# A change to a kernel

A Trainium2 kernel in raw Bass. Each change is traced through the code before it is run; then its result is given, and at the end why.

## The inputs

From the reference program:

~~~python
D_MODEL = 1024
BATCH = 1
SEQ = 512
DEPTH = 1
GRID_W = 64
CTX_LEN = 256
N_MOD = 6
DIFF_HEADS = 4
DIFF_DH = 64
DIFF_VD = 2 * DIFF_DH
ATTN_WIDTH = DIFF_HEADS * DIFF_VD
HY_WIDTH = D_MODEL - ATTN_WIDTH
HY_ORDER = 2
HY_DIRS = 2
HY_EMB_DIM = 33
HY_BANDS = (HY_EMB_DIM - 1) // 2
HY_FILTER_ORDER = 64
HY_DECAY_TARGET = 1e-2
HY_FAST_DECAY_PCT = 0.3
HY_SLOW_DECAY_PCT = 1.5
Q_COLS = DIFF_HEADS * 2 * DIFF_DH
K_COLS = Q_COLS
V_COLS = ATTN_WIDTH
HY_COLS = (HY_ORDER + 1) * HY_WIDTH
IN_COLS = Q_COLS + K_COLS + V_COLS + HY_COLS
MIX_WIDTH = ATTN_WIDTH + HY_WIDTH
D_FF = 2816
SHORT_CONV = 3
ROPE_BASE = 10000.0
QBLOCK = 128
EPS = 1e-6
F32 = jnp.float32
MEM_LEN = 256
MIX_WIDTH_2 = D_MODEL
HGRN_WIDTH = MIX_WIDTH_2 // 2
MLSTM_WIDTH = MIX_WIDTH_2 - HGRN_WIDTH
HGRN_HEADS = 4
HGRN_HEAD_DIM = HGRN_WIDTH // HGRN_HEADS
MLSTM_HEADS = 4
MLSTM_HEAD_DIM = MLSTM_WIDTH // MLSTM_HEADS
CONV_WIDTH = 5
XATTN_HEADS = 4
XATTN_HEAD_DIM = D_MODEL // XATTN_HEADS
CHUNK = 64
def setup_inputs(seed=0):
    out = dict(first_inputs(seed))
    for name, value in second_inputs(seed + 1).items():
        if name != "x":
            out[name + "_2"] = value
    return out
def setup_inputs(seed=0):
    import zlib
    import numpy as np
    out = dict(_drawn_inputs(seed))
    spreads = {}
    factors = {'norm_mix': 8.0,
     'norm_ffn': 8.0,
     'lam_q1': 8.0,
     'lam_k1': 8.0,
     'lam_q2': 3.715,
     'lam_k2': 24.747,
     'subln': 8.0,
     'hy_conv_b': 8.0,
     'hy_freq': 8.0,
     'hy_norm': 8.0,
     'ffn_conv_b': 8.0,
     'norm_xattn_2': 8.0,
     'norm_mem_2': 7.825,
     'hgrn_norm_2': 2.779,
     'mlstm_conv_b_2': 8.0,
     'mlstm_norm_2': 3.15,
     'norm_mlp_2': 6.518}
    for name, (base, spread) in spreads.items():
        noise = np.random.default_rng([zlib.crc32(name.encode()), seed]).standard_normal(out[name].shape)
        drawn = base * np.exp(spread * noise) if base else spread * noise
        out[name] = __import__('jax').numpy.asarray(drawn.astype(out[name].dtype))
    for name, factor in factors.items():
        out[name] = (out[name] * factor).astype(out[name].dtype)
    return out
~~~

## The kernel

This version passes the check below. Parts that the changes do not touch are left out, as marked.

~~~python
import math
from contextlib import ExitStack
import concourse.bass as bass
from concourse import mybir
import numpy as np
F32 = mybir.dt.float32
I32 = mybir.dt.int32
ALU = mybir.AluOpType
ACT = mybir.ActivationFunctionType
AX = mybir.AxisListType.X
P = 128
D = 1024
L = 512
# ... lines 14 to 16 left out
NT = L // P
# ... lines 18 to 173 left out
    j += [f"out3_{m}" for m in range(KD)]
    j += ["norm_mlp"]
    for q in range(MQ):
        j += [f"mup_{n}" for n in range(MH * q, MH * q + MH)]
        j += [f"mdown_{n}" for n in range(KD * q, KD * q + KD)]
    j += ["norm_fin"]
    return {n: i for i, n in enumerate(j)}
def level_group(n, m):
    m -= n % 3 == 0
    return 3 * n + m if 0 <= m < 3 else None
def hgrn_groups():
    out = []
    for hp in range(2):
        hs = (2 * hp, 2 * hp + 1)
        out.append([f"lv_{h}_0" for h in hs])
        for bs in LEVELS:
            out.append([f"lv_{h}_{bs}" for h in hs])
        out.append([f"lv_{h}_256" for h in hs] + [f"lv_{h}_512_{n}" for h in hs for n in range(2)])
    return out
def slab_plan():
    s = [(f"mod", n, f"mods_{n // 2}") for n in range(4)]
    s += [("k", 0, "kct_1"), ("q", 0, "q_3"), ("v", 0, f"v_{V_ORDER[-1]}")]
    s += [("hy", n, f"hy_{4 * n + 3}") for n in range(3)]
    s += [("mod", n, f"mod_{n}") for n in range(8, 12)]
    s += [("out", n, f"out_{4 * n + 3}") for n in range(2)]
    for half in range(2):
        a = FFH[0] // 2 * half
        s += [("up", n, f"up_{4 * n + 3}") for n in range(a, a + FFH[half] // 2)]
        s += [("down", n, f"down_{2 * n + 1}") for n in range(4 * half, 4 * half + 4)]
    s += [(f"in2", n, f"{k}_3") for n, k in enumerate(["hq", "ff", "fb"] + PROJECTIONS)]
    s += [("out2", n, f"out2_{4 * n + 3}") for n in range(2)]
    s += [("xk", n, f"xkt_{n}_1") for n in range(2)] + [("xv", n, f"xv_{n}_1") for n in range(2)]
    s += [("xq", n, f"xq_{4 * n + 3}") for n in range(2)]
    s += [("xo", n, f"out3_{4 * n + 3}") for n in range(2)]
    for q in range(MQ):
        s += [(kind, n, f"{kind}_{4 * n + 3}") for kind in ("mup", "mdown") for n in (2 * q, 2 * q + 1)]
    return {(k, n): (i, last) for i, (k, n, last) in enumerate(s)}, [x for x in s]
SPLIT_KINDS = ("k", "v", "q", "out", "up", "down", "out2", "xk", "xv", "xq", "xo", "mup", "mdown")
LOW_TILES = {("out2", 1): 70, ("xk", 0): 32, ("xk", 1): 70, ("xv", 0): 40}
FB_SPLIT = 1
HI_SPLIT = 5
OWN_KEYS = 6
GAINED_LOW = {2: (0, 1), 3: (2,), 5: (3, 4), 6: (5, 6)}
MID_TILES = {0: range(0, 4), 2: range(4, 8)}
IN2_SPLIT = 6
HIGH_HOMES = {1: (32, 40), 3: (54, 74), 4: (58, 70), 5: (54, 50)}
def split_plan(slab_list):
    return {k: i for i, k in enumerate([(k, n) for k, n, _ in slab_list
                                        if k in SPLIT_KINDS or (k == "in2" and n < IN2_SPLIT) or (k, n) == ("hy", 0)])}
def operand_plan():
    rest = [(n, k) for n in ("hx1", "hc", "mix", "ffn", "xg", "hx", "mix2", "mem", "xa", "ao", "mlp") for k in range(KD)]
    return {k: i for i, k in enumerate(rest)}
def norm_plan():
    n = [("norm_x", KD), ("norm_ctx", KD)]
    n += [(f"norm_o_{h}", 1) for h in range(HEADS)]
    n += [("norm_hy", HC)]
    n += [("norm_ffn", KD), ("norm_mix2", KD), ("norm_mid", KD)]
    n += [(f"norm_ho_{h}", 1) for h in range(HEADS)]
    n += [("norm_mem", KD), ("norm_xa", KD), ("norm_mlp", KD), ("norm_fin", KD)]
    out, at = {}, 0
    for name, k in n:
        out[name] = (at, k)
        at += 0 if name == "norm_mlp" else k
    return out
def high_part(v):
    bits = np.ascontiguousarray(v, np.float32).view(np.uint32).astype(np.uint64)
    bits = (bits + 0x7FF + ((bits >> 12) & 1)) & 0xFFFFF000
    return bits.astype(np.uint32).view(np.float32)
def transform_tables():
    def turns(a, b, parts):
        return math.pi * (np.outer(a, b) % (2 * parts)) / parts
    f32 = np.float32
    taps = np.concatenate([np.arange(0, L, 2), np.arange(1, L, 2)])
    half = 2 * np.arange(L // 2) + 1
    odd = np.concatenate([half, 2 * L - half])
    arg = turns(taps, half, 2 * L)
    dft_k = np.concatenate([np.cos(arg), -np.sin(arg)], axis=1).astype(f32)
    arg = turns(2 * np.arange(L // 2) - (L - 1), odd, 4 * L)
    dft_z = np.concatenate([np.cos(arg), -np.sin(arg)], axis=1).astype(f32)
    dft_z_hi = high_part(dft_z)
# ... lines 254 to 260 stand in the diff
    slabs, slab_list = slab_plan()
    norms = norm_plan()
    split_no = split_plan(slab_list)
    operand_no = operand_plan()
    NJ = len(jobs)
    gate_rows = nc.dram_tensor("gate_rows", (64, L), F32).ap()
    x_rest = nc.dram_tensor("x_rest", (P, KD, L), F32).ap()
    with ExitStack() as ctx:
        def sb(name, shape, dt=F32):
            return ctx.enter_context(nc.sbuf_tensor(name, shape, dt))
        sems = {}
        def sem(name):
            if name not in sems:
                sems[name] = ctx.enter_context(nc.semaphore(name))
            return sems[name]
        R32 = mybir.dt.float32r
        W = sb("weight_slots", [P, 2, 4096])
        W_lo = nc.alloc_sbuf_tensor_at("weight_slots_lo", [P, 2, 4096], R32, offset=nc.sbuf_base - 4 * 2 * 4096)
        TILES = 84
        GAP, GAP_AT = 16, 78
        arena = sb("arena", [P, TILES * 512 + GAP])
        arena_at = nc.sbuf_base - 4 * (TILES * 512 + GAP)
        par = sb("params", [P, NPAR])
        con = sb("consts", [P, NCON])
        ones = sb("ones", [P, P])
        hy_par = sb("hy_par", [P, 4])
        silu = sb("silu_c", [P, KD, 38])
        masks = nc.alloc_sbuf_tensor_at("level_masks", [P, len(LEVELS), P], mybir.dt.uint8, offset=nc.sbuf_base - 4 * 32 * KD)
        pick = sb("pick_rows", [P, 8])
        mod = sb("mod", [P, 48, 2])
        gain_x = sb("gain_x", [P, KD])
        gain_c = sb("gain_c", [P, KD])
        gain_f = sb("gain_f", [P, KD])
        gain_mix2 = sb("gain_mix2", [P, KD])
        subln = sb("subln_scaled", [P, 1])
        lam = sb("lam", [P, 4])
        stat = sb("softmax_stats", [P, 2, 16])
        refs = sb("hgrn_refs", [P, 4, 16])
        eps = sb("eps", [P, 1])
        neg_taps = sb("neg_taps", [P, NT + 1])
        pool_note = sb("pool_note", [P, 1])
        mod_note = sb("mod_note", [P, 1])
        rstd = sb("rstd", [P, 512])
        PS = [ctx.enter_context(nc.psum_tensor(f"bank{b}", [P, 512], F32)) for b in range(8)]
        def word_of(a):
            return 512 * a + (GAP if a >= GAP_AT else 0)
        def tiles(a, n):
            return arena[:, word_of(a):word_of(a) + 512 * n].rearrange("p (a b) -> p a b", b=512)
        def parts(name, a, n):
            return nc.alloc_sbuf_tensor_at(name, [P, n, 512], R32, offset=arena_at + 4 * word_of(a))[:]
        def tile(a):
            return arena[:, word_of(a):word_of(a) + 512]
        def words(a, n):
            return arena[:, word_of(a):word_of(a) + n]
        def pc(name, i=0, n=1):
            a = PCOL[name][0] + i
            return par[:, a:a + n]
        def cc(name):
            a, b = CCOL[name]
            return con[:, a:b]
        ident = cc("ident")
        Kdft = tiles(62, 4)
        Bdft = words(56, 8 * 256).rearrange("p (f t) -> p f t", f=8)
        folded = words(12, 4 * 512).rearrange("p (c d t) -> p c d t", c=HC, d=2)
        ctxT = words(66, KD * CTX).rearrange("p (k t) -> p k t", k=KD)
        Kre = [tiles(16 + 9 * o, 4) for o in range(2)]
        Kim = [tiles(20 + 9 * o, 4) for o in range(2)]
        u = tiles(34, 12)
        Psum_f = [tiles(34, 4), tiles(42, 4)]
        Diff_f = [tiles(38, 4), tiles(52, 4)]
        raw = tiles(34, 4)
        rot_a, rot_b = [tile(38), tile(39)], [tile(42), tile(43)]
        mod_ring = [tile(a) for a in (40, 41, 44, 45)]
        mod_acc = mod_row = [tile(24), tile(33)]
        w4 = words(46, 2048)
        kall = words(46, HEADS * KEYS).rearrange("p (m t) -> p m t", m=HEADS)
        qT = tiles(52, 4)
        hc = words(52, KD * CTX).rearrange("p (k t) -> p k t", k=KD)
        delta = words(56, 2048)
        delta_row = words(25, 2048)[0:1, :]
# ... lines 341 to 416 left out
        tri = words(40, 2 * P).rearrange("p (d t) -> p d t", d=2)
        ceiling = tile(40)[:, 2 * P:4 * P].rearrange("p (d t) -> p d t", d=2)
# ... lines 419 to 505 left out
        def _(sp):
# ... lines 507 to 518 left out
            load(neg_taps[:], tables["neg_taps"], "neg_taps")
# ... lines 520 to 541 left out
            load(Kdft, tables["dft_k"].rearrange("(t p) f -> p t f", p=P), "dft_k")
# ... lines 543 to 562 left out
            load(Bdft, tables["idft_y"].rearrange("(f p) t -> p f t", p=P), "idft")
# ... lines 564 to 641 left out
        def _(pe):
# ... lines 643 to 827 left out
            loaded(pe, "dft_k")
# ... lines 829 to 932 left out
            for o in range(2):
# ... lines 934 to 947 left out
                loaded(pe, "dft_z")
                loaded(pe, "dft_z_lo")
# ... lines 950 to 963 left out
                loaded(pe, "idft")
# ... lines 965 to 1364 left out
        def _(act):
# ... lines 1366 to 1444 left out
            loaded(act, "neg_taps")
            def decays(o):
                for i in range(8 * o, 8 * o + 8):
# ... lines 1448 to 1457 left out
                    no_first_tap = {"bias": neg_taps[:, NT:NT + 1]} if (t, d) == (0, 1) else {}
                    A(dec[i % 2], delta[:, 512 * (2 * o + d):512 * (2 * o + d) + 512], ACT.Exp,
                      scale=neg_taps[:, t:t + 1], **no_first_tap).then_inc(sem("dec_ready"), 1)
# ... lines 1461 to 2794 left out
                            dve.wait_ge(sem("relu2"), m + 1 + MH * q)
                            dve.wait_ge(sem("sq_hi"), m + 1 + MH * q)
                            V.tensor_tensor(sq_lo[:, m, :], rsq[m % 2], sq_hi[:, m, :].bitcast(F32), ALU.subtract).then_inc(sem("sq_lo"), 1)
                    else:
                        for m in range(4 * (n - 2) + 1, 4 * (n - 2) + 4):
                            part_out(q, m)
            def part_out(q, m):
                j = j0 + MH + m
                dve.wait_ge(psum_full, j + 1 + 16 * q)
                V.tensor_tensor(xb[:, m, :], PS[j % 8][:], xb[:, m, :], ALU.add).then_inc(psum_free[j % 8], 1)
            with dve.Fori(0, MQ - 1) as q:
                mlp_part(q, False)
            mlp_part(MQ - 1, True)
            for m in range(KD):
                evicted(dve, f"mdown_{KD * (MQ - 1) + m}")
            normalise("norm_fin", lambda k: xb[:, k, :], lambda k: pc("norm_final_2", k), lambda k: hx[:, k, :])
        @block.gpsimd
        def _(pool):
            G = nc.gpsimd
            G.memset(eps[:], EPS)
            G.memset(ones[:], 1.0).then_inc(sem("ones_ready"), 1)
            def load(dst, src, name):
                pool.dma_start(dst, src).then_inc(sem("ld_" + name), 16)
            def add_square(name, k, width=L):
                i = sq_at[name, k]
                acc = tile(norm_acc[name])[:, 0:width]
                pool.wait_ge(sq_ready, i + 1)
                if k > 1:
                    pool.wait_ge(sq_added, sq_count[sq_at[name, k - 1]])
                G.tensor_tensor(acc, acc, sq[i % 2][:, 0:width], ALU.add).then_inc(sq_added, 1)
            def add_squares(name, width=L):
                for k in range(1, norms[name][1] - 1 + (name in ONE_SUM)):
                    add_square(name, k, width)
            add_squares("norm_ctx", CTX)
            done(pool, "KOim_1_1")
            for i in range(KD * len(SUMMED_MODS)):
                s, k = divmod(i, KD)
                s += SUMMED_MODS[0]
                if i >= 4:
                    pool.wait_ge(sem("mod_added"), i - 3)
                pool.dma_start(mod_ring[i % 4], io["w_mod"][P * k:P * k + P, 512 * s:512 * s + 512]).then_inc(sem(f"ld_mod_row{i % 4}"), 16)
            done(pool, f"hy_{3 * HC - 1}")
            load(Zdft, tables["dft_z"].rearrange("(t p) f -> p t f", p=P), "dft_z")
            done(pool, f"wt_{HEADS - 1}_{NT - 1}_1")
            load(Zdft_lo, tables["dft_z_lo"].rearrange("(t p) f -> p t f", p=P), "dft_z_lo")
            def spectrum_sums(o):
                for m in range(HC - 1):
                    ta, tb = hyt[m % 2]
                    pool.wait_ge(sem("spec"), 2 * (HC * o + m + 1))
                    G.tensor_tensor(Y[:, m, :], Y[:, m, :], ta, ALU.subtract).then_inc(sem("y_added"), 1)
                    evicted(pool, f"Zre_{o}_{m}")
                    evicted(pool, f"Zim_{o}_{m}")
                    G.tensor_tensor(Y[:, 4 + m, :], Y[:, 4 + m, :], tb, ALU.add).then_inc(sem("y_added"), 1)
            spectrum_sums(0)
            spectrum_sums(1)
            def split_half(kind, n, e):
                s, a, b = slab_halves(kind, n)[e]
                pool.wait_ge(w_hi, 2 * split_no[kind, n] + e + 1)
                G.tensor_tensor(W_lo[:, s, a:b], W[:, s, a:b], W_hi[:, s, a:b].bitcast(F32), ALU.subtract).then_inc(w_lo, 1)
            for e in range(2):
                split_half("out", 0, e)
            done(pool, "y_1_3")
            load(x, io["xT"].rearrange("(k p) t -> p k t", p=P), "x2")
            add_squares("norm_hy")
            add_squares("norm_ffn")
            for m in range(KD):
                done(pool, f"out_{m}")
            G.memset(wgate, 0.0).then_inc(sem("wgate_zero"), 1)
            pool.wait_ge(sem("wgate_zero"), 1)
            for g in range(4):
                with nc.allow_non_contiguous_dma("four gate columns"):
                    pool.dma_start(wgate[:, :, 32 * g:32 * g + 4], io["w_in_2"][:, 4608 + 4 * g:4612 + 4 * g].rearrange(
                        "(k p) c -> p k c", p=P)).then_inc(sem("ld_wgate"), 16)
            for k in range(1, KD):
                for name in ("norm_mid", "norm_mix2"):
                    add_square(name, k)
            done(pool, "ff_3")
            load(masks_f, io["masks"].rearrange("p (n t) -> p n t", t=P), "masks")
            done(pool, "fb_3")
            load(tiles(82, 2), io["bias_rows"].partition_broadcast(P).rearrange("p (a t) -> p a t", a=2), "bias_rows")
# ... lines 2875 to 2881 stand in the diff
                    for n, j in enumerate(range(NT) if d == 0 else range(NT - 1, -1, -1)):
                        own, at = slice(P * j, P * j + P), slice(P * n, P * n + P)
                        if h == 0:
                            if n == 0:
                                pool.wait_ge(sem("D_diag"), d + 1)
                            G.tensor_tensor(mD(0, "fb"[d])[n][:, own], m_diag[d][:, at], tri[:, d, :], ALU.mult).then_inc(sem("D_masked"), 1)
                            continue
                        if n == 0:
                            pool.wait_ge(sem(f"ld_br{h}{d}"), 16)
                        if h == 1:
                            pool.wait_ge(sem("D_masked"), 4 * d + n + 1)
                        else:
                            pool.wait_ge(sem("D_own"), 8 * (h - 2) + 4 * d + n + 1)
                        G.tensor_tensor(m_diag[d][:, at], br_rows[h - 1][d][:, own], ceiling[:, d, :], ALU.add).then_inc(sem("br_masked"), 1)
            pool.wait_ge(sem("D_own"), 8 * (HEADS - 1))
            done(pool, "gcol")
            load(memT, io["memT"].rearrange("(k p) t -> p k t", p=P), "mem")
            for e in range(2):
                split_half("out2", 0, e)
            add_squares("norm_mem", MEM)
            for name in ("norm_xa", "norm_mlp", "norm_fin"):
                add_squares(name)
def columns(v):
    v = np.asarray(v, np.float32).reshape(-1)
    return v.reshape(-1, P).T
def shape_constants():
    f32 = np.float32
    con = np.zeros((P, NCON), f32)
    con[:, slice(*CCOL["ident"])] = np.eye(P)
    p = np.arange(P)
    partner = np.where(p % 32 < 16, p + 16, p - 16)
    swap = np.zeros((P, P), f32)
    swap[partner, p] = 1
    con[:, slice(*CCOL["swap"])] = swap
    s, t = np.meshgrid(p, p, indexing="ij")
    tri = np.concatenate([s <= t, s >= t], axis=1).astype(f32)
    times = np.linspace(0.0, 1.0, L, dtype=f32)
    con[:, slice(*CCOL["neg_t"])] = -times.reshape(NT, P).T
    masks = np.zeros((P, len(LEVELS), P), f32)
    for n, b in enumerate(LEVELS):
        masks[:, n] = (s // b == t // b) & ((s % b < b // 2) != (t % b < b // 2))
    tok = np.arange(L)
    inv = f32(10000.0) ** (-np.arange(16, dtype=f32) / f32(16))
    pos = np.where((p % 64 < 32)[:, None], tok // 64, tok % 64).astype(f32)
    ang = (pos * inv[p % 16][:, None]).astype(f32).astype(np.float64)
    sign = np.where(p % 32 < 16, -1.0, 1.0)[:, None]
    rope = np.concatenate([np.cos(ang), sign * np.sin(ang)]).astype(f32)
    bands = 16
    w = (f32(2.0 * math.pi) * np.arange(L, dtype=f32)[:, None] / f32(L)).astype(f32)
    f = np.linspace(1e-4, bands - 1, bands, dtype=f32)[None, :]
    fw = (f * w).astype(f32).astype(np.float64)
    z = np.concatenate([times[:, None], np.cos(fw), -np.sin(fw)], axis=1).astype(f32)
    fast, slow = math.log(1e-2) / 0.3, math.log(1e-2) / 1.5
    delta = np.abs(np.linspace(fast, slow, 4 * HW, dtype=f32))
    k = np.arange(L)
    arg = 2 * math.pi * (np.outer(k, k) % (2 * L)) / (2 * L)
    nyq = np.where(k % 2, -1.0, 1.0)
    im = -np.sin(arg)
    im[:, 0] = nyq
    dft = np.concatenate([np.cos(arg), im], axis=1).astype(f32)
    weight = np.where(k == 0, 1.0, 2.0)[:, None] / (2 * L)
    ire, iim = weight * np.cos(arg), -weight * np.sin(arg)
    iim[0] = nyq / (2 * L)
    idft = np.concatenate([ire, iim]).astype(f32)
    return {"consts": con, "tri": tri, "masks": masks.reshape(P, -1), "rope": rope, "pos": np.ascontiguousarray(z.T), "delta": delta,
            "dft": dft, "idft": idft}
def kernel(**inputs):
    import concourse.bacc as bacc
    from concourse.bass_utils import run_bass_kernel_spmd
    a = {n: np.asarray(v) for n, v in inputs.items()}
    par = np.zeros((P, NPAR), np.float32)
    def put(name, cols, rows=P):
        lo, hi = PCOL[name]
        par[:rows, lo:hi] = cols
    for name in ("norm_mix", "norm_ffn", "final_norm", "b_mod", "subln", "hy_conv_w", "hy_conv_b", "hy_skip",
                 "hy_norm", "ffn_conv_w", "ffn_conv_b", "norm_mix_2", "norm_xattn_2", "norm_mem_2", "norm_mlp_2",
                 "norm_final_2", "hgrn_norm_2", "mlstm_conv_w_2", "mlstm_conv_b_2", "mlstm_norm_2"):
        put(name, columns(a[name]))
    put("hy_b", np.stack([a["hy_b1"][0], a["hy_b2"][0], a["hy_b3"][0]], 1), 64)
    put("hy_freq", a["hy_freq"].reshape(64, 1), 64)
    put("cc", np.stack([columns(a["c"]), columns(a["c_ctx"])], 2).reshape(P, 16))
# ... lines 2963 to 2971 left out
    arrays = {
        "params": par, "xT": a["x"][0].T, "ctxT": a["ctx"][0].T, "memT": a["mem_2"][0].T,
        "hy_w123": w123, "hy_w4": a["hy_w4"][0],
        "lam": np.concatenate([a[n][0] for n in ("lam_q1", "lam_k1", "lam_q2", "lam_k2")]),
        "bias_rows": np.concatenate([b_in[1536:2048], b_in[3584:4096]]),
# ... lines 2977 to 2986 left out
    return np.ascontiguousarray(r.results[0]["out_T"].T).reshape(1, L, D)
~~~

## The check

Each version is built for the chip and then run in the instruction-level simulator with its race detector on. The run must end, and the outputs must be finite and agree with the reference within bounds. A version can fail by a data race, a semaphore race, a deadlock, NaN or inf, wrong values, a read of memory that it has not written, or a refusal by the build. The simulator fills memory that was never written with NaN and refuses most reads of bytes that still belong to an earlier tile.

## Change 1, to the kernel above

~~~diff
--- before.py
+++ after.py
@@ -254,7 +254,7 @@
     arg = turns(odd, half, 4 * L)
     idft = (np.concatenate([np.cos(arg), -np.sin(arg)]) / L).astype(f32)
     times = np.linspace(0.0, 1.0, L, dtype=f32)[taps]
-    return {"dft_k": dft_k, "dft_z": dft_z_hi, "dft_z_lo": dft_z - dft_z_hi, "idft_y": idft, "neg_taps": np.concatenate([-times.reshape(NT, P).T, np.where(np.arange(P) == 0, -1e30, 0.0)[:, None]], axis=1).astype(f32)}
+    return {"dft_k": dft_k, "dft_z": dft_z_hi, "dft_z_lo": dft_z - dft_z_hi, "idft_y": idft, "neg_taps": np.concatenate([-times.reshape(NT, P).T, np.where(np.arange(P) == 0, -1000.0, 0.0)[:, None]], axis=1).astype(f32)}
 def two_blocks(nc, io, out_dram):
     tables = {n: nc.inline_tensor(v, name="table_" + n).ap() for n, v in transform_tables().items()}
     jobs = job_plan()
@@ -2875,7 +2875,7 @@
             done(pool, "ho_3")
             load(tri, io["tri"].rearrange("p (d t) -> p d t", d=2), "tri")
             loaded(pool, "tri")
-            G.tensor_scalar(ceiling, tri, 1e30, -1e30, ALU.mult, ALU.add).then_inc(sem("ceiling"), 1)
+            G.tensor_scalar(ceiling, tri, 1e30, -1000.0, ALU.mult, ALU.add).then_inc(sem("ceiling"), 1)
             pool.wait_ge(sem("ceiling"), 1)
             for h in range(HEADS):
                 for d in range(2):
~~~

### Trace

1. Hunk one alters one constant of the inline table `neg_taps`: column NT, row 0 goes from -1e30 to -1000.0; the other rows stay 0.0. It feeds SBUF `neg_taps` [P, NT+1] and then the bias of one ScalarE `ACT.Exp`. Hunk two alters the added constant of `G.tensor_scalar(ceiling, tri, 1e30, -1e30, ALU.mult, ALU.add)` to -1000.0. It touches `ceiling` (half of tile 40) and, through it, `m_diag`. No semaphore, shape, slot or index changes in either hunk.

2. Hunk one, the values. NT = 512/128 = 4, so the table is [128, 5]. Column 4 is -1000.0 at partition 0 and 0.0 elsewhere. The reader is `no_first_tap = {"bias": neg_taps[:, NT:NT + 1]} if (t, d) == (0, 1) else {}`, with `scale=neg_taps[:, t:t + 1]`. The Trainium skill says ACTIVATE computes func(scale * in + bias) in one fused multiply-add.

3. At t = 0, partition 0, the tap is index 0 of `taps` (even indices first), so time 0.0 and scale -0.0. The argument is -0.0 * delta + (-1000.0) = -1000.0 for any finite delta. Is exp(-1000) still exactly zero in fp32? The least subnormal is near exp(-103.3), so -1000 is far under it and the low saturation gives 0. Before, exp(-1e30) was 0 as well. Partitions 1 to 127 get bias 0.0, as before. The masked tap therefore remains zero.

4. Who else reads column 4? The visible reads are the bias above and `neg_taps[:, t:t + 1]` for t in 0..3. The load is `load(neg_taps[:], tables["neg_taps"], "neg_taps")` with the wait `loaded(act, "neg_taps")`, both unchanged. Hunk one closes as harmless.

5. Hunk two, the values. `tri` is loaded from `np.concatenate([s <= t, s >= t], axis=1)`, so it holds 0.0 and 1.0 only. The old form gave 1*1e30 - 1e30 = 0 where tri is 1, and 0 - 1e30 = -1e30 where tri is 0: a ceiling of 0 on allowed pairs and a huge negative on forbidden ones.

6. The new form gives 1*1e30 - 1000 where tri is 1. The fp32 spacing at 1e30 is about 7.6e22, so the sum rounds to 1e30. Where tri is 0 it gives -1000. Could the multiply constant have been altered too? The added line reads `tri, 1e30, -1000.0, ALU.mult, ALU.add`, so it stays 1e30. The allowed entries become 1e30 instead of 0.

7. Where does it go? `G.tensor_tensor(m_diag[d][:, at], br_rows[h - 1][d][:, own], ceiling[:, d, :], ALU.add).then_inc(sem("br_masked"), 1)` for h = 1, 2, 3. First trip: h = 1, d = 0, n = 0, j = 0, columns 0..127. With s <= t, partition 0 has all 128 entries allowed, so every word becomes br + 1e30 = 1e30. The br term is wholly lost, being far below 7.6e22. Middle: h = 2, d = 0, n = 2, own 256..383, the same. Last: h = 3, d = 1, n = 3, j = 0, with s >= t allowed; the same.

8. Could the name "ceiling" mean a min operand, where 1e30 would be harmless? The printed operator is `ALU.add`, so the value enters the sum. Could a later min against another bound rescue it? The readers of `m_diag` for h >= 1, which increment `D_own`, stand in left-out lines. Whatever they do, the br value is gone from allowed diagonal entries; head 0 is built apart through `ALU.mult` with `tri`.

9. What do the results become? The name `D_own` and the -1e30 mask indicate an exponential of this sum as a decay matrix. An exp of 1e30 overflows to inf, and inf then meets matmuls, sums or a normaliser, where inf*0, inf-inf or inf/inf gives NaN. The mLSTM normaliser would divide inf by inf. If instead a clamp stood between, the numbers would be finite but wrong, since the br term is lost. The exponential reader itself is not printed.

10. Synchronisation: the `ceiling` wait, the `D_masked` and `D_own` waits and the `br_masked` increments keep their counts. GpSimd writes SBUF with legal immediates as before. No race, hang or refusal follows.

11. Weighing: hunk one is neutral, with exp(-1000) = 0. Hunk two breaks the cancellation 1e30 - 1e30, certain on every schedule, putting 1e30 into the diagonal log-decays of heads 1 to 3. The forecast is an overflow to inf in the exponential, met before any comparison of outputs; finite wrong values are the second possibility.

Verdict before the run: it produces NaN or inf (chance of passing: 2 in 100).

### Result

The version produced NaN or inf.

~~~text
NonfiniteError: dt.float32@arena_set+9216:[[43024, 128], [1, 128]]_acted has 8256 nonfinite elements, 50.390625%
~~~

## Trying a fix

Step 6 found it. The 8256 nonfinite elements equal 128 * 129 / 2, the allowed triangle with its diagonal, 50.390625% of one 128 by 128 block; 43024 is the arena row, 84 * 512 + 16. The multiplier must equal 1000.0 to cancel the new -1000.0.

~~~diff
--- before.py
+++ after.py
@@ -2876,5 +2876,5 @@
             load(tri, io["tri"].rearrange("p (d t) -> p d t", d=2), "tri")
             loaded(pool, "tri")
-            G.tensor_scalar(ceiling, tri, 1e30, -1000.0, ALU.mult, ALU.add).then_inc(sem("ceiling"), 1)
+            G.tensor_scalar(ceiling, tri, 1000.0, -1000.0, ALU.mult, ALU.add).then_inc(sem("ceiling"), 1)
             pool.wait_ge(sem("ceiling"), 1)
             for h in range(HEADS):
~~~

Allowed pairs get 1000 - 1000 = 0 exactly, so their br value survives, and forbidden pairs get -1000. No count, slot or wait moves. The remaining risk is a forbidden entry whose gate sums within one block of 128 approach 1000, or a left-out reader that needs a larger bound. Such sums are likely near a few hundred at most, so exp should still give zero, and a pass is likely. Chance of passing: 93 in 100.

The patched version passed the check.

The run confirms that 1000.0 and -1000.0 cancel on allowed pairs and that both masks at -1000.0 pass with the inputs drawn; the patched version was not run on a chip. The patch cures the fault and keeps both hunks' new constants. It does not bring back the margin of -1e30, which the change had given up: the forecast's "a few hundred at most" is a guess at gate sums and left-out readers, and one pass does not prove it for other inputs.

## Why change 1 failed

The rule comes from the code's arithmetic: the added constant must be the exact negative of the multiplier, because `tri` holds only 0 and 1 and an allowed pair has to add 0 to its `br_rows` value. Before the change, 1e30 and -1e30 protected these lines by cancelling exactly. A chip would be harmed too, because the wrong 1e30 is ordinary fp32 arithmetic; no chip run is shown.

The trace in hindsight. The forecast before the first run was right, and by the right cause. Step 6 decided it. One detail is false: step 3 credits the low saturation with the 0, but the Trainium skill's page "ScalarE activation tables: per-element evaluation and per-set limits" keeps the low saturation for small exponents, and an argument of large exponent such as -1000 selects the high saturation cubic of its sign; nothing in the forecast turns on it. Step 9 rested on left-out lines: the exponential was inferred from the names, and its talk of a normaliser dividing inf by inf was a guess, as the check stopped earlier, at the `_acted` values. The result settles the doubt left in steps 8 and 9: no clamp kept the activation's output finite. The conclusion of steps 2 to 4, that the `neg_taps` change is harmless, is borne out in the simulator: the patched version keeps -1000.0 there.

To carry over. When a mask is made from 0/1 values by a multiply and an add whose constants cancel, evaluate both cases after either constant changes; a bias that is added alone, as in `neg_taps`, has no partner to match.
